# A change to a kernel

A Trainium2 kernel in raw Bass. Each change is traced through the code before it is run; then its result is given, and at the end why.

## The inputs

From the reference program:

~~~python
D_MODEL = 1024
BATCH = 1
SEQ = 128
DEPTH = 2
DEC_BATCH = 1
DEC_SEQ = 128
PAST_LEN = 128
GRID_W = 64
EPS = 1e-6
MIN_GATE = 1e-30
ROPE_BASE = 10000.0
Q_BLOCK = 128
H_DA = 8
DA_QK = 32
DA_V = 64
H_RET = 4
RET_DK = 64
RET_DV = 64
RET_CHUNK = 64
H_HG = 4
HG_DK = 64
HG_DV = 64
HG_CHUNK = 16
D_DA_QK = H_DA * 2 * DA_QK
D_DA_V = H_DA * DA_V
D_RET_QK = H_RET * RET_DK
D_RET_V = H_RET * RET_DV
D_HG_K = H_HG * HG_DK
D_HG_V = H_HG * HG_DV
IN_SPLITS = (D_DA_QK, D_DA_QK, D_DA_V,
             D_RET_QK, D_RET_QK, D_RET_V, D_RET_V,
             D_HG_K, D_HG_K, D_HG_K, D_HG_V, D_HG_V)
D_IN = 2 * D_DA_QK + D_DA_V + 2 * D_RET_QK + 2 * D_RET_V + 3 * D_HG_K + 2 * D_HG_V
D_MIX = D_DA_V + D_RET_V + D_HG_V
N_EXPERTS = 16
N_GROUPS = 4
EXPERTS_PER_GROUP = 4
TOP_K = 2
D_EXPERT = 512
MASKED_SCORE = -2.0
kernel_name = "hybrid_diffusion_prefix_step"
~~~

The reference program's inputs, by name, type and shape:

~~~text
x_prompt: float32 [1, 128, 1024]
x_sample: float32 [1, 128, 1024]
cache_k: float32 [1, 2, 128, 8, 2, 32]
cache_v: float32 [1, 2, 128, 8, 64]
state_ret: float32 [1, 2, 2, 4, 64, 64]
state_hgrn: float32 [1, 2, 2, 4, 64, 64]
c: float32 [1, 1024]
c_ctx: float32 [1024]
w_in: float32 [2, 1024, 3840]
w_out: float32 [2, 1024, 1024]
w_ada: float32 [2, 1024, 6144]
b_ada: float32 [2, 6144]
norm_mix: float32 [2, 1024]
norm_ffn: float32 [2, 1024]
da_qnorm: float32 [2, 32]
da_knorm: float32 [2, 32]
da_lambda: float32 [2, 4, 32]
da_subln: float32 [2, 64]
ret_decay: float32 [2, 2, 4]
ret_norm: float32 [2, 64]
hg_lb: float32 [2, 256]
hg_norm: float32 [2, 64]
w_router: float32 [1024, 16]
router_bias: float32 [16]
w_gate: float32 [2, 16, 1024, 512]
w_up: float32 [2, 16, 1024, 512]
w_down: float32 [2, 16, 512, 1024]
~~~

## The kernel

This version passes the check below. Parts that the changes do not touch are left out, as marked.

~~~python
import itertools
import math
from contextlib import ExitStack
import numpy as np
import concourse.bass as bass
from concourse import mybir
from concourse.alu_op_type import AluOpType as ALU
P = 128
D = 1024
KC = D // P
L = 2
NG = 2
# ... lines 13 to 15 left out
NE, DE = 16, 512
# ... lines 17 to 28 left out
KH = KC // 2
BLK = 512
# ... lines 31 to 39 left out
N_TOK = 2560
LN_LOW = 2.0 ** -60
GRID_W = 64
def host_constants():
# ... lines 44 to 59 left out
    rows = P // GRID_W
# ... lines 61 to 101 left out
class Counts:
# ... lines 103 to 105 left out
        self.last = None
# ... lines 107 to 115 left out
    def before(self, sem, l=None):
        return self.value(sem, f"L{self.l if l is None else l}", 0)
    def of(self, *label, l=None):
        return self.sem(self.find(label, l)[0])
    def at(self, *label, l=None):
        return self.value(*self.find(label, l))
    def makes(self, *label):
        self.last = (label[0], *self.led.made(label[0], label))
        return self.sem(label[0])
    def last_value(self):
        return self.value(*self.last)
    def claim(self, b):
        where, n = self.led.made(f"bank{b}_claim")
        t = self.led.totals
        for w in SECTIONS:
            t[(f"bank{b}_free", w)] = t.get((f"bank{b}_full", w), 0)
        return self.value(f"bank{b}_free", where, n - 1)
    def fills(self, b, *label):
        self.led.made(f"bank{b}_full", label)
        return self.sem(f"bank{b}_full")
    def freed(self, read, *label):
        sem, where, n = self.find(read)
        sem = sem.replace("_full", "_free")
        if label:
            self.led.found[((where, self.led.turn) if where[0] == "T" else where, *label)] = (sem, where, n)
        self.last = (sem, where, n)
        return self.sem(sem)
    def bank(self, *read):
        return int(self.find(read)[0][4])
# ... lines 145 to 150 left out
def build(nc, io, known, final=False):
# ... lines 152 to 158 left out
    with ExitStack() as ctx:
        sems = {}
        def S(name):
            if name not in sems:
                sems[name] = ctx.enter_context(nc.semaphore(name))
            return sems[name]
        def sb(name, *shape):
            return ctx.enter_context(nc.sbuf_tensor(name, [P, *shape], f32))
        ps = ctx.enter_context(nc.psum_tensor("ps", [P, 8, BLK], f32))
        ring = sb("ring", RING, KH, BLK)
        x = sb("x", NG, D)
        proj = sb("proj", NG, N_TOK)
        xs = sb("xs", NG, D)
        hnT = sb("hnT", KC, NG * P)
        modX, modG = sb("modX", BLK), sb("modG", BLK)
        modTs = sb("modT", L, 4, KC, NG)
        C = {}
# ... lines 176 to 199 left out
        wrt, rbias = C["wrt"].rearrange("p (k e) -> p k e", k=KC), C["rbias"]
# ... lines 201 to 207 left out
        stat = sb("stat", NG, 64)
        sq, t1, nsq = sb("sq", D), sb("t1", D), sb("nsq", BLK)
# ... lines 210 to 224 left out
        gt, seatno = sb("gt", NG, NE), sb("seatno", NG, NE)
# ... lines 226 to 231 left out
        rt = sb("rt", 14, NG, NE)
        pf = proj[:].rearrange("p g n -> p (g n)")
        ge, gs, act = (pf[:, i * BLK:(i + 1) * BLK] for i in range(3))
        actT = pf[:, 3 * BLK:4 * BLK].rearrange("p (k s) -> p k s", k=KE)
        xT = pf[:, 4 * BLK:6 * BLK].rearrange("p (k s) -> p k s", k=KC)
        ys = pf[:, 6 * BLK:8 * BLK].rearrange("p (h n) -> p h n", h=2)
        by_group = lambda a: a.rearrange("p (g s) -> p g s", g=NG)
        seat, seatG, picked_token, seatT1 = (by_group(pf[:, 4 * D + i * NG * P:4 * D + (i + 1) * NG * P]) for i in range(4))
        seatT = (by_group(part(modX, 0, NG * P)), seatT1, by_group(part(modX, NG * P, NG * P)))
        gathered_rows = (sq[:].rearrange("p (k q) -> p k q", k=KC), t1[:].rearrange("p (k q) -> p k q", k=KC))
# ... lines 242 to 247 stand in the diff
        zeros = zero[:].bitcast(mybir.dt.bfloat16)
        def flat_slot(s):
            if s < RING:
                return ring[:, s].rearrange("p k n -> p (k n)")
            return (eP[:, 1], wT[:].rearrange("p a n -> p (a n)"), home_qc[:], home_ra[:], home_kd[:])[s - RING]
        kept = {"e0": eP[:, 0], "e1": eP[:, 1], "wT": flat_slot(HOME["wT"]), "kc": home_kc[:], "es": home_es[:],
                "hn": hnT[:].rearrange("p k t -> p (k t)"), "xy": xy[:].rearrange("p a h t -> p (a h t)"), "fa": fa[:]}
        def by_k(s, n):
            return flat_slot(s)[:, 0:KH * n].rearrange("p (k n) -> p k n", n=n)
        def tok(g):
            return slice(g * P, (g + 1) * P)
# ... lines 259 to 272 left out
        w_ada = ap["w_ada"].rearrange("l (p k) (v n) -> p l k v n", k=KC, n=D)
# ... lines 274 to 285 left out
        def _(sp):
# ... lines 287 to 291 left out
            def load(dst_cols, src, s=None):
# ... lines 293 to 300 left out
                sp.dma_start(dst_cols(s), src).then_inc(S(f"slot{s}_loaded"), 16)
# ... lines 302 to 372 left out
        def _(pe):
# ... lines 374 to 376 left out
            def mm(*a, **k):
                ins = nc.tensor.matmul(*a, **k)
                return ins
            def pay(ins):
                if owed:
                    s = owed.pop(0)
                    ins.then_inc(S(f"{s}_spent" if s in KEPT else f"slot{s}_used"), 1)
                return ins
# ... lines 385 to 390 left out
            def sweep(out, lhs, rhs, n, free_group=False):
                for k in range(n):
                    last = mm(out, lhs(k), rhs(k), start=(k == 0), stop=(k == n - 1), skip_group_check=free_group)
                    if k < n - 1:
                        pay(last)
                return last
            def step_pattern(i, d):
                return C["tri"][:, (2 * i + d) * P:(2 * i + d + 1) * P]
            def bank_of_transposes(label, sources, b=None):
                if b is None:
                    b = (0, 3)[n_tr[0] % 2]
                    n_tr[0] += 1
                pe.wait_ge(S(f"bank{b}_free"), c.claim(b))
                for i, src in enumerate(sources):
                    last = nc.tensor.transpose(ps[:, b, i * P:(i + 1) * P], src, C["ident"][:])
                    if i < len(sources) - 1:
                        pay(last)
                last.then_inc(c.fills(b, *label), 1)
            def transposed(stage, rows, g, banks=(None, None)):
                pe.wait_ge(c.of(rows, g), c.at(rows, g))
# ... lines 411 to 413 left out
            def stream_zeros(b, n):
                for _ in range(n):
                    mm(ps[:, b, :], zeros[:, 0:P], zeros[:, 0:BLK], start=True, stop=True, skip_group_check=True)
            def claim_for_norm():
                b = (0, 3)[n_tr[0] % 2]
                n_tr[0] += 1
                pe.wait_ge(S(f"bank{b}_free"), c.claim(b))
                return b
            def normalized_group(stage, factors, g, ahead=None, first=None):
                xv = xs[:, g].rearrange("p (k q) -> p k q", k=KC)
                for h in range(2):
                    b = claim_for_norm() if h or first is None else first
                    if not h and ahead is not None:
                        ahead(b)
                    pe.wait_ge(c.of(factors, g, h), c.at(factors, g, h))
                    for k in range(KH):
                        last = nc.tensor.transpose(ps[:, b, k * P:(k + 1) * P], xv[:, KH * h + k, :], C["ident"][:])
                        if k < KH - 1:
                            pay(last)
                    last.then_inc(c.fills(b, stage + "T", g, h), 1)
            def copied_group(stage, g):
                for h in range(2):
                    pe.wait_ge(c.of(stage + "S", g, h), c.at(stage + "S", g, h))
# ... lines 437 to 440 left out
            def ada_step(l, what, k):
                b = 1
                if k == 0:
                    pe.wait_ge(S(f"bank{b}_free"), c.claim(b))
# ... lines 445 to 451 left out
                if k == KC - 1:
                    last.then_inc(c.fills(b, "ada", l, what), 1)
# ... lines 454 to 458 left out
            for l in range(L):
# ... lines 460 to 462 left out
                def modulation_by_feature(l, norm, b=0):
                    pe.wait_ge(c.of("modX", l, norm), c.at("modX", l, norm))
                    pe.wait_ge(S(f"bank{b}_free"), c.claim(b))
# ... lines 466 to 469 left out
                    last.then_inc(c.fills(b, "modT", l, norm), 1)
# ... lines 471 to 490 left out
                def next_bank():
                    b = next(turn_of_banks)
                    pe.wait_ge(S(f"bank{b}_free"), c.claim(b))
                    return b
                def by_head(name, p, ss):
# ... lines 496 to 504 left out
                    last.then_inc(c.fills(b, "projP", name, p), 1)
                    if p:
                        owed.extend(ss)
                def by_head_and_group(name, p, ss, b):
# ... lines 509 to 521 left out
                    last.then_inc(c.fills(b, "projP", name, p), 1)
                def queries_by_head_pair(ss):
# ... lines 524 to 529 left out
                    last.then_inc(c.fills(b, "projP", "q"), 1)
                    owed.extend(ss)
                def by_head_pair(a, hp, ss, b=None):
# ... lines 533 to 538 left out
                    if hp:
                        last.then_inc(c.fills(b, "projP", "r", a), 1)
# ... lines 541 to 543 left out
                def by_token(name, g, half, ss, b=None):
# ... lines 545 to 549 left out
                    if half:
                        last.then_inc(c.fills(b, "projP", name, g), 1)
# ... lines 552 to 554 left out
                def diagonal(g):
                    pe.wait_ge(c.of("hq"), c.at("hq"))
                    b = 4 + 2 * g
                    pe.wait_ge(S(f"bank{b}_free"), c.claim(b))
                    for h in range(HR):
                        last = mm(ps[:, b, h * P:(h + 1) * P], X[:, h, tok(g)], Y[:, h, tok(g)], start=True, stop=True)
                    last.then_inc(c.fills(b, "hD", g), 1)
                def level(g, lv):
                    b = 4 + 2 * g
                    for r in range(2):
                        pe.wait_ge(S(f"bank{b + r}_free"), c.claim(b + r))
                    pe.wait_ge(c.of("hX", g, lv), c.at("hX", g, lv))
                    pe.wait_ge(c.of("hY", g, lv), c.at("hY", g, lv))
                    for h in range(HR):
                        for r, (keys, queries) in enumerate(((X, Y), (Y, X))):
# ... lines 570 to 573 left out
                            if h == HR - 1:
                                last.then_inc(c.fills(b + r, "hS", g, lv, r), 1)
                            else:
                                pay(last)
                def hg_values(g):
# ... lines 579 to 588 left out
                    last.then_inc(c.fills(b, "ho", g), 1)
# ... lines 590 to 592 left out
                def end_state(i, name, vals):
                    b = 2
                    pe.wait_ge(S(f"bank{b}_free"), c.claim(b))
# ... lines 596 to 598 left out
                    last.then_inc(c.fills(b, name + "state"), 1)
# ... lines 600 to 603 left out
                def da_scores(g, p):
                    nk, nm = 1 + g, 4 // (1 + g)
                    for j in range(4):
                        pe.wait_ge(S(f"bank{4 + j}_free"), c.claim(4 + j))
# ... lines 608 to 611 left out
                    for mi in range(nm):
                        m = p * nm + mi
                        for j in range(4):
# ... lines 615 to 617 left out
                            if mi == nm - 1:
                                last.then_inc(c.fills(4 + j, "score", g, p, j), 1)
# ... lines 620 to 625 left out
                def da_values(g, p):
# ... lines 627 to 637 left out
                    last.then_inc(c.fills(b, "dao", g, p), 1)
                def ret_scores(g):
                    for hl in range(2):
                        pe.wait_ge(S(f"bank{4 + 2 * g + hl}_free"), c.claim(4 + 2 * g + hl))
                    pe.wait_ge(c.of("projS", "r", 0), c.at("projS", "r", 0))
                    pe.wait_ge(c.of("projS", "r", 1), c.at("projS", "r", 1))
                    for hp in range(2):
                        for hl in range(2):
                            q = slice(64 * hl, 64 * hl + 64)
                            last = mm(ps[:, 4 + 2 * g + hl, hp * P:(hp + 1) * P], rkT[q, hp, tok(g)], rqT[q, hp, tok(g)], start=True, stop=True)
                            if hp:
                                last.then_inc(c.fills(4 + 2 * g + hl, "rS", g, hl), 1)
                def ret_values(g):
# ... lines 651 to 661 left out
                    last.then_inc(c.fills(b, "ro", g), 1)
# ... lines 663 to 721 left out
                bank_of_transposes(("ctxkT", 1), [ctxk[:, m * P:(m + 1) * P] for m in range(4)], next(turn_of_banks))
# ... lines 723 to 738 left out
                da_values(1, 0)
                by_token("s", 0, 1, ss, b)
                modulation_by_feature(l, 1, next(turn_of_banks))
                da_weights(1, 1)
                bank_of_transposes(("rkd",), [rkT[:, hp, tok(0)] for hp in range(2)], next(turn_of_banks))
                b = by_token("s", 1, 0, ss)
                ret_values(0)
                by_token("s", 1, 1, ss, b)
                ada_behind("s")
# ... lines 748 to 759 stand in the diff
                out_slots = [[slot(), slot()]]
                copied_group("mix", 0)
                out_of(0, 0)
                out_of(1, 0)
                transposed("mix", "mixed", 1)
                end_state(0, "r", T_RV)
                out_slots.append([slot(), slot()])
                out_of(2, 0)
                out_of(3, 0)
                copied_group("mix", 1)
                out_of(0, 1)
                out_of(1, 1)
# ... lines 772 to 793 stand in the diff
                stream_zeros(2, 9 if l else 7)
                pe.wait_ge(c.of("picks", 0), c.at("picks", 0))
                picked = rt[:, 13]
                mm(ps[:, 2, 0:NG * NE], step_pattern(1, 1), picked.rearrange("p g e -> p (g e)"), start=True, stop=False, skip_group_check=True)
                mm(ps[:, 2, NE:2 * NE], C["ones"][:], picked[:, 0], start=False, stop=True, skip_group_check=True)
                for g in range(NG):
                    last = mm(ps[:, 2, 2 * NE:3 * NE], C["ones"][:], picked[:, g], start=(g == 0), stop=(g == 1), skip_group_check=True)
                last.then_inc(c.fills(2, "ahead"), 1)
                for g in range(NG):
                    for h in range(2):
                        pe.wait_ge(c.of("rowsS", g, h), c.at("rowsS", g, h))
                pe.wait_ge(S("bank0_free"), c.claim(0))
                stream_zeros(0, 5)
                mm(ps[:, 0, :], zeros[:, 0:P], zeros[:, 0:BLK], start=True, stop=True).then_inc(c.fills(0, "idle"), 1)
                mm(ps[:, 0, :], zeros[:, 0:P], zeros[:, 0:BLK], start=True, stop=True).then_inc(S("bank0_free"), 1)
                pe.wait_ge(S("rounds"), l + 2)
                c.cum[l + 1] = count_of_rounds(pe, l + 1)
                with pe.Fori(c.cum[l], c.cum[l + 1]) as r:
# ... lines 812 to 814 left out
                    def gather():
                        led.turn = 0
                        pe.wait_ge(c.of("seat", 0), c.at("seat", 0))
                        for half in range(2):
                            pe.wait_ge(S(f"bank{half}_free"), c.claim(half))
                            for k in range(KH):
                                for g in range(NG):
                                    last = mm(ps[:, half, k * P:(k + 1) * P], rows[:, g, KH * half + k, :], seat[:, g, :], start=(g == 0), stop=(g == 1))
                                    if not (k == KH - 1 and g):
                                        pay(last)
                            last.then_inc(c.fills(half, "xT", half), 1)
                    def scatter(t, h):
# ... lines 827 to 829 left out
                        for g in range(NG):
                            pay(mm(ps[:, 4 + 2 * g + h, :], seatT[t % 3][:, g, :], ys[:, h, :], start=False, stop=False, skip_group_check=True))
# ... lines 832 to 845 left out
                    for t in range(TURNS):
                        led.turn = t
                        for i in range(2):
                            pe.wait_ge(S(f"bank{2 + i}_free"), c.claim(2 + i))
# ... lines 850 to 865 left out
                            last.then_inc(c.fills(2 + i, "gu", i), 1)
# ... lines 867 to 877 left out
                        for h in range(2):
                            pe.wait_ge(S(f"bank{2 + h}_free"), c.claim(2 + h))
                        for half in range(2):
# ... lines 881 to 886 left out
                            for h in range(2):
# ... lines 888 to 895 left out
                                if half:
                                    last.then_inc(c.fills(2 + h, "yP", h), 1)
# ... lines 898 to 909 left out
                for b in range(4, 8):
                    pe.sem_inc(c.fills(b, "y", b - 4), 1)
            assert not owed
        @block.vector
        def _(dve):
            c = Counts(led, S)
            led.where = "start"
            tt, ts, stt = v.tensor_tensor, v.tensor_scalar, v.scalar_tensor_tensor
            step = ["dve_step"]
            def st(ins, *label):
                ins.then_inc(c.makes(*(label or (step[0],))), 1)
                dve.wait_ge(S(c.last[0]), c.last_value())
# ... lines 922 to 939 left out
            for l in range(L):
                c.l = l
                led.where = f"L{l}"
                modT = modTs[:, l]
                def normed(stage, g):
                    dve.wait_ge(c.of(stage + "r", g), c.at(stage + "r", g))
# ... lines 946 to 948 left out
                def modulation_by_feature(l, norm):
                    dve.wait_ge(c.of("modT", l, norm), c.at("modT", l, norm))
# ... lines 951 to 956 left out
                    ins.then_inc(c.freed(("modT", l, norm)), 1)
                    dve.wait_ge(S(c.last[0]), c.last_value())
# ... lines 959 to 962 left out
                def shifted(stage, a, halves):
                    dve.wait_ge(c.of("modS", l, a, l=l - (a == 0)), c.at("modS", l, a, l=l - (a == 0)))
                    for g, h in halves:
                        dve.wait_ge(c.of(stage + "T", g, h), c.at(stage + "T", g, h))
                        b = c.bank(stage + "T", g, h)
                        for k in range(4):
                            kc = 4 * h + k
                            ins = ts(hnT[:, kc, tok(g)], ps[:, b, k * P:(k + 1) * P], modT[:, 2 * a + 1, kc, one(g)], modT[:, 2 * a, kc, one(g)], ALU.mult, ALU.add)
                        ins.then_inc(c.freed((stage + "T", g, h), stage + "S", g, h), 1)
                        dve.wait_ge(S(c.last[0]), c.last_value())
                if l == 0:
                    for h in range(2):
                        dve.wait_ge(c.of("hn1T", 0, h), c.at("hn1T", 0, h))
                        b = c.bank("hn1T", 0, h)
                        v.tensor_copy(hnT[:, KH * h:KH * (h + 1), 0:P], ps[:, b].rearrange("p (k t) -> p k t", k=KH)).then_inc(c.freed(("hn1T", 0, h)), 1)
                        dve.wait_ge(S(c.last[0]), c.last_value())
# ... lines 979 to 1028 left out
                def gates(p):
# ... lines 1030 to 1032 left out
                    ts(E, ps[:, b], -80.0, None, ALU.max).then_inc(c.freed(("projP", "f", p), "zc", p), 1)
                    dve.wait_ge(S(c.last[0]), c.last_value())
# ... lines 1035 to 1046 left out
                def queries():
# ... lines 1048 to 1052 left out
                    for to, at in ((Y, 0), (X, 64)):
                        for hl in range(2):
                            q = slice(64 * hl, 64 * hl + 64)
                            ins = tt(to[at:at + 64].rearrange("p (hp hl) t -> p hl hp t", hl=2)[:, hl], dhd(ps[q, b]), dhd(E[q]), ALU.mult)
                            if to is X and hl:
                                ins.then_inc(c.freed(("projP", "q"), "hq"), 1)
                                dve.wait_ge(S(c.last[0]), c.last_value())
# ... lines 1060 to 1071 left out
                def evac_block(name, g=0):
                    dve.wait_ge(c.of("projP", name, g), c.at("projP", name, g))
                    b = c.bank("projP", name, g)
                    v.tensor_copy(proj[:, g, T_OF[name]:T_OF[name] + BLK], ps[:, b]).then_inc(c.freed(("projP", name, g), "projS", name, g), 1)
                    dve.wait_ge(S(c.last[0]), c.last_value())
                def weights(g, p):
                    s = eslot(g, p)
                    for i in range(2):
                        dve.wait_ge(c.of("wPT", g, p, i), c.at("wPT", g, p, i))
                        v.tensor_copy(wT[:, s, i * BLK:(i + 1) * BLK], ps[:, c.bank("wPT", g, p, i)]).then_inc(c.freed(("wPT", g, p, i), "wT", g, p, i), 1)
                        dve.wait_ge(S(c.last[0]), c.last_value())
                def hg_keys():
                    dve.wait_ge(c.of("hkd"), c.at("hkd"))
                    v.tensor_copy(kd[:, 1].rearrange("p h n -> p (h n)"), ps[:, c.bank("hkd")]).then_inc(c.freed(("hkd",), "hkdS"), 1)
                    dve.wait_ge(S(c.last[0]), c.last_value())
                def diagonal(g):
# ... lines 1088 to 1090 left out
                    tt(A[:, g], ps[:, b].rearrange("p (h t) -> p h t", h=HR), C["ident"][:].rearrange("p (o t) -> p o t", o=1).broadcast_to([P, HR, P]), ALU.mult).then_inc(c.freed(("hD", g)), 1)
                    dve.wait_ge(S(c.last[0]), c.last_value())
                def level(g, lv):
# ... lines 1094 to 1100 left out
                    for r in range(2):
# ... lines 1102 to 1105 left out
                        v.copy_predicated(out=half_blocks(A[:, g], lv, 1 - r), mask=mask, data=ps[:, bank, 0:256].rearrange("p (h n b) -> p h n b", h=HR, b=b)).then_inc(c.freed(("hS", g, lv, r), *lab), 1)
                        dve.wait_ge(S(c.last[0]), c.last_value())
# ... lines 1108 to 1137 left out
                def group_norm(read, n, w, g, at, base):
# ... lines 1139 to 1145 left out
                    tt(out, ps[:, b, 0:m].rearrange("p (h d) -> p h d", h=n), sums.rearrange("p (h o) -> p h o", o=1).broadcast_to([P, n, 64]), ALU.mult).then_inc(c.freed(read), 1)
                    dve.wait_ge(S(c.last[0]), c.last_value())
# ... lines 1148 to 1157 left out
                def query_columns(g):
                    dve.wait_ge(c.of("daqT", g), c.at("daqT", g))
                    v.tensor_copy(qT[:, g], ps[:, c.bank("daqT", g)].rearrange("p (m t) -> p m t", m=4)).then_inc(c.freed(("daqT", g), "qT", g), 1)
                    dve.wait_ge(S(c.last[0]), c.last_value())
# ... lines 1162 to 1184 left out
                def ret_decayed(g):
                    for hl in range(2):
# ... lines 1187 to 1189 left out
                        tt(pick(rA[:, g]), ps[:, 4 + 2 * g + hl, 0:256].rearrange("p (h t) -> p h t", h=2), pick(decT[:]), ALU.mult).then_inc(c.freed(("rS", g, hl), *lab), 1)
                        dve.wait_ge(S(c.last[0]), c.last_value())
# ... lines 1192 to 1232 left out
                st(tt(rqi[:], rqT[:, :, tok(1)].rearrange("p (o h) t -> p o h t", o=1).broadcast_to([P, 2, 2, P]), decin[:], ALU.mult), "rqi", 1)
# ... lines 1234 to 1245 left out
                tt(kd[:, 0].rearrange("p h (r d) -> p h r d", r=2), ps[:, c.bank("rkd"), 0:256].rearrange("p (h o d) -> p h o d", h=HR, o=1).broadcast_to([P, HR, 2, DR]), decend[:].rearrange("p h (r o) -> p h r o", o=1).broadcast_to([P, HR, 2, DR]), ALU.mult).then_inc(c.freed(("rkd",), "rkdS"), 1)
                dve.wait_ge(S(c.last[0]), c.last_value())
                swish("rg", T_RG, (0,))
                gated_norm("ro", rnorm, 0, 24, 512, T_RG, "mixed", 0)
                swish("rg", T_RG, (1,))
                def mixed_columns(g):
                    dve.wait_ge(c.of("mixT", g, 0), c.at("mixT", g, 0))
                    v.tensor_copy(hnT[:, 0:KH, tok(g)], ps[:, c.bank("mixT", g, 0)].rearrange("p (k t) -> p k t", k=KH)).then_inc(c.freed(("mixT", g, 0), "mixS", g, 0), 1)
                    dve.wait_ge(S(c.last[0]), c.last_value())
                da_norm(1, 1)
# ... lines 1256 to 1261 stand in the diff
                    dve.wait_ge(c.of("out", n, g), c.at("out", n, g))
                    tt(t1[:, 0:256], ps[:, 4 + 2 * (n % 2) + g, 0:256], gbuf1[:, g, sl], ALU.mult).then_inc(c.freed(("out", n, g)), 1)
                    dve.wait_ge(S(c.last[0]), c.last_value())
                    lab = ("x1", g) if n == 3 else ("x1_begun", g) if n == 2 else ()
                    st(tt(x[:, g, sl], x[:, g, sl], t1[:, 0:256], ALU.add), *lab)
                for n in range(4):
                    first_residual(n, 0)
                first_residual(0, 1)
                normed("xn2", 0)
                first_residual(1, 1)
                shifted("hn2", 1, ((0, 0),))
# ... lines 1273 to 1280 stand in the diff
                st(ts(rt[:, 3], rt[:, 3], 1.0, None, ALU.add))
                st(v.reciprocal(sc, rt[:, 3]))
                st(tt(sel, sc, rbias[:].rearrange("p (o e) -> p o e", o=1).broadcast_to([P, NG, NE]), ALU.add))
                four = sel.rearrange("p g (q m) -> p (g q) m", m=4)
                sums = rt[:, 3:5].rearrange("p i g e -> p (i g e)")[:, 0:6 * 4 * NG].rearrange("p (q m) -> p q m", m=6)
                st(tt(sums[:, :, 0:4].rearrange("p q (i j) -> p q i j", i=2), four[:, :, 0:2].rearrange("p q (i o) -> p q i o", o=1).broadcast_to([P, 4 * NG, 2, 2]),
                      four[:, :, 2:4].rearrange("p q (o j) -> p q o j", o=1).broadcast_to([P, 4 * NG, 2, 2]), ALU.add))
                st(tt(sums[:, :, 4:6], four[:, :, 0:4:2], four[:, :, 1:4:2], ALU.add))
                st(red(rt[:, 5, :, 0:4], sums.rearrange("p (g q) m -> p g q m", g=NG), ALU.max))
                def first_best(vals, rank, n, pick, tmp):
                    m = stat[:, 0, 0:NG]
                    bc = lambda a: a.rearrange("p (g o) -> p g o", o=1).broadcast_to([P, NG, n])
                    st(red(m, vals, ALU.max))
                    st(tt(tmp, vals, bc(m), ALU.is_equal))
                    st(tt(tmp, tmp, C[rank][:].rearrange("p (o e) -> p o e", o=1).broadcast_to([P, NG, n]), ALU.mult))
                    st(red(m, tmp, ALU.max))
                    st(tt(pick, tmp, bc(m), ALU.is_equal))
                first_best(rt[:, 5, :, 0:4], "rank4", 4, rt[:, 6, :, 0:4], rt[:, 7, :, 0:4])
                grp = rt[:, 6, :, 0:4].rearrange("p g (q o) -> p g q o", o=1).broadcast_to([P, NG, 4, 4])
                st(ts(rt[:, 8, :, 0:4], rt[:, 6, :, 0:4], 2.0, -2.0, ALU.mult, ALU.add))
                st(tt(G4(rt[:, 9]), G4(sel), grp, ALU.mult))
                st(tt(G4(rt[:, 9]), G4(rt[:, 9]), rt[:, 8, :, 0:4].rearrange("p g (q o) -> p g q o", o=1).broadcast_to([P, NG, 4, 4]), ALU.add))
                first_best(rt[:, 9], "rank16", NE, rt[:, 10], rt[:, 11])
                st(stt(out=rt[:, 9], in0=rt[:, 10], scalar=-1e30, in1=rt[:, 9], op0=ALU.mult, op1=ALU.add))
                first_best(rt[:, 9], "rank16", NE, rt[:, 12], rt[:, 11])
                st(tt(rt[:, 13], rt[:, 10], rt[:, 12], ALU.add), "picks", 0)
                st(tt(rt[:, 10], rt[:, 13], sc, ALU.mult))
                st(red(stat[:, 0, 0:NG], rt[:, 10]))
                st(v.reciprocal(stat[:, 0, 2:4], stat[:, 0, 0:NG]))
                st(tt(gt[:], rt[:, 10], stat[:, 0, 2:4].rearrange("p (g o) -> p g o", o=1).broadcast_to([P, NG, NE]), ALU.mult))
                st(ts(rt[:, 9], rt[:, 13], -FAR, FAR, ALU.mult, ALU.add))
                dve.wait_ge(c.of("ahead"), c.at("ahead"))
                st(tt(seatno[:], rt[:, 9], ps[:, 2, 0:NG * NE].rearrange("p (g e) -> p g e", g=NG), ALU.add))
                red(need[:, 0:1], ps[:, 2, 2 * NE:3 * NE], ALU.max).then_inc(c.freed(("ahead",)), 1)
                dve.wait_ge(S(c.last[0]), c.last_value())
                n_over = NG * P // SLOTS
                st(tt(need[:, 1:1 + n_over], C["over"][:], need[:, 0:1].broadcast_to([P, n_over]), ALU.is_lt))
# ... lines 1318 to 1336 left out
                with dve.Fori(c.cum[l], c.cum[l + 1]) as r:
# ... lines 1338 to 1355 left out
                    v.tensor_copy(seatT[1], by_group(both[:, NG * P:2 * NG * P])).then_inc(c.freed(("seatT",), "seatTs"), 1)
                    dve.wait_ge(S(c.last[0]), c.last_value())
                    for t in range(TURNS):
# ... lines 1359 to 1362 left out
                        if t == TURNS - 1:
                            ts(seatno[:], seatno[:], -float(SLOTS), None, ALU.add).then_inc(S("later_seats"), 1)
# ... lines 1365 to 1369 left out
                        tt(gs, ps[:, 2], ge, ALU.mult).then_inc(c.freed(("gu", 0)), 1)
                        dve.wait_ge(S(c.last[0]), c.last_value())
                        dve.wait_ge(c.of("gu", 1), c.at("gu", 1))
                        tt(act, ps[:, 3], gs, ALU.mult).then_inc(c.freed(("gu", 1), "act"), 1)
                        dve.wait_ge(S(c.last[0]), c.last_value())
                        if t + 2 < TURNS:
# ... lines 1376 to 1378 left out
                            v.tensor_copy(seatT[(t + 2) % 3], by_group(ps[:, 1, 0:NG * P])).then_inc(c.freed(("seatT",), "seatTs"), 1)
                            dve.wait_ge(S(c.last[0]), c.last_value())
                            led.turn = t
                        dve.wait_ge(c.of("yP", 1), c.at("yP", 1))
                        v.tensor_copy(ys[:, 1], ps[:, 3]).then_inc(c.freed(("yP", 1), "ys", 1), 1)
                        dve.wait_ge(S(c.last[0]), c.last_value())
# ... lines 1385 to 1387 left out
                for g in range(NG):
                    for h, to in enumerate((first_product[g], nsq[:])):
                        sums = f"round_sums{max(2 * g + h, 1)}"
                        dve.wait_ge(S(sums), c.value(sums, f"A{l}", 0))
                        tt(to, ps[:, 4 + 2 * g + h], gbuf2[:, g, h * BLK:(h + 1) * BLK], ALU.mult).then_inc(c.freed(("y", 2 * g + h), "x2p", g, h), 1)
                        dve.wait_ge(S(c.last[0]), c.last_value())
                    st(tt(x[:, g, BLK:D], x[:, g, BLK:D], nsq[:], ALU.add), "x2", g)
        @block.scalar
        def _(acte):
            c = Counts(led, S)
            led.where = "start"
            def st(ins, *label):
                ins.then_inc(c.makes(*(label or (step[0],))), 1)
                acte.wait_ge(S(c.last[0]), c.last_value())
            act_ = nc.scalar.activation
            step = ["act_step"]
            def ex_(out, in_, scale=1.0, **k):
                return act_(out, in_, AF.Exp, scale=scale, **k)
            def rstd(g, cols_, n, label):
                a = stat[:, g, cols_]
                st(act_(a, a, AF.Ln, bias=epsc[:, 0:1], scale=1.0 / n))
                st(ex_(a, a, -0.5), *label)
            def evac(read, out, *label, fn=None):
                acte.wait_ge(c.of(*read), c.at(*read))
                b = c.bank(*read)
                src = ps[:, b]
                (nc.scalar.copy(out, src) if fn is None else fn(src)).then_inc(c.freed(read, *label), 1)
                acte.wait_ge(S(c.last[0]), c.last_value())
# ... lines 1416 to 1420 left out
            st(ex_(sile[:].rearrange("p g k -> p (g k)"), condT[:].rearrange("p g k -> p (g k)"), -1.0), "sile", 0)
            led.found[(led.where, "sile")] = led.found[(led.where, "sile", 0)]
            acte.wait_ge(c.of("begin_dma"), c.at("begin_dma"))
            for l in range(L):
                c.l = l
                led.where = f"L{l}"
                modT = modTs[:, l]
                def squares(stage):
                    for g in range(NG):
                        acte.wait_ge(S("x2"), c.before("x2") - (NG - 1 - g if l else 0))
                        if l:
# ... lines 1432 to 1442 stand in the diff
                    st(ex_(stat[:, g, 2:3], stat[:, g, 2:3], -0.5), "xn2r", g)
                def store(dst, src, name="stored"):
                    acte.dma_start(dst, src).then_inc(S(name), 16)
                    led.made(name, (name,), 16)
                squares("xn1")
                acte.wait_ge(S("stored"), c.before("stored"))
                if l:
                    acte.wait_ge(S("stored_state"), c.before("stored_state"))
                def modulation(l, what, norm):
# ... lines 1452 to 1460 stand in the diff
                            kc = 4 * h + k
                            ins = act_(hnT[:, kc, P:2 * P], ps[:, b, k * P:(k + 1) * P], AF.Identity, bias=modT[:, 2 * a, kc, 1:2], scale=modT[:, 2 * a + 1, kc, 1:2])
                        ins.then_inc(c.freed((stage + "T", 1, h), stage + "S", 1, h), 1)
                        acte.wait_ge(S(c.last[0]), c.last_value())
                if l == 0:
                    for h in range(2):
                        evac(("hn1T", 1, h), None, fn=lambda src: nc.scalar.copy(hnT[:, KH * h:KH * (h + 1), P:2 * P], src.rearrange("p (k t) -> p k t", k=KH)))
                    modulation(0, "x", 0)
                    acte.wait_ge(c.of("modS", 0, 0), c.at("modS", 0, 0))
                    for k in range(KC):
                        ins = act_(hnT[:, k, P:2 * P], hnT[:, k, P:2 * P], AF.Identity, bias=modT[:, 0, k, 1:2], scale=modT[:, 1, k, 1:2])
# ... lines 1472 to 1474 left out
                    for l_ in range(L):
                        st(ex_(lbin[:, l_], lbt[:, l_]), "lbe", l_)
                    led.found[(led.where, "lbe")] = led.found[(led.where, "lbe", L - 1)]
                else:
                    shifted("hn1", 0)
                def gate_rows(l):
                    if l:
                        acte.wait_ge(c.of("gates_out", l=0), c.at("gates_out", l=0))
                    evac(("ada", l, "g"), modG[:], "gate_rows", l)
                def layer_constants():
# ... lines 1485 to 1488 left out
                    st(ex_(lam[:, 2:4], lam[:, 0:2]), "lamexp", 0)
                    led.found[(led.where, "lamexp")] = led.found[(led.where, "lamexp", 0)]
                    st(ex_(rdec[:], rdec[:]), "rdec", 0)
# ... lines 1492 to 1494 left out
                    for d in range(2):
                        for h in range(HR):
                            lab = ("decT", 0) if (d and h == HR - 1) else ()
                            st(ex_(t1[:, h * P:(h + 1) * P] if d else decT[:, h], C["dist"][:, d * P:(d + 1) * P], rdec[:, d * HR + h:d * HR + h + 1]), *lab)
# ... lines 1499 to 1525 left out
                def exponentials(g, p):
# ... lines 1527 to 1529 left out
                    for j in range(4):
# ... lines 1531 to 1534 left out
                        ins.then_inc(c.freed(("score", g, p, j), *lab), 1)
                        acte.wait_ge(S(c.last[0]), c.last_value())
# ... lines 1537 to 1547 left out
                for p in range(2):
                    acte.wait_ge(c.of("zc", p), c.at("zc", p))
                    st(ex_(e2[:, p], e2[:, p], -1.0), "ze", p)
                acte.wait_ge(c.of("projP", "q"), c.at("projP", "q"))
                acte.wait_ge(c.of("hk", 0), c.at("hk", 0))
                st(ex_(e2[:, 0], ps[:, c.bank("projP", "q")], -1.0), "qe", 0)
# ... lines 1554 to 1563 left out
                evac(("dakT", 0), kTs[:].rearrange("p m t -> p (m t)"), "kT", 0)
# ... lines 1565 to 1568 left out
                evac(("dakT", 1), None, "kT", 1, fn=lambda src: nc.scalar.copy(cT[:, :, 0, :], src.rearrange("p (m t) -> p m t", m=4)))
                evac(("ctxkT", 1), None, "kTc", 1, fn=lambda src: nc.scalar.copy(cT[:, :, 1, :], src.rearrange("p (m t) -> p m t", m=4)))
# ... lines 1571 to 1577 left out
                acte.wait_ge(c.of("projS", "v", 0), c.at("projS", "v", 0))
                store(ap["o_k"][0].rearrange("l t h r d -> t l (h r d)")[:, one(l)].rearrange("t l n -> t (l n)"), proj[:, 0, T_K:T_K + BLK])
                store(ap["o_v"][0].rearrange("l t h d -> t l (h d)")[:, one(l)].rearrange("t l n -> t (l n)"), proj[:, 0, T_V:T_V + BLK])
                weights(1, 1)
                swish("rg", "s", T_RG, (0,))
                squares_of(HR, 24, "ro", 0)
                acte.wait_ge(c.of("projP", "s", 1), c.at("projP", "s", 1))
                st(ex_(swish_of["rg"][:, 1], ps[:, c.bank("projP", "s", 1), 256:512], -1.0), "rg", 1)
                evac_block("s")
# ... lines 1587 to 1592 stand in the diff
                mixed_columns(1)
                end_state(0, "r")
# ... lines 1595 to 1606 stand in the diff
                c.cum[l + 1] = count_of_rounds(acte, l + 1)
                with acte.Fori(c.cum[l], c.cum[l + 1]) as r:
                    c.t = r
                    led.where = f"T{l}"
                    step[0] = "act_turn"
                    def gathered(t):
                        led.turn = t
                        for half in range(2):
                            evac(("xT", half), None, "xTs", half, fn=lambda src: nc.scalar.copy(xT[:, KH * half:KH * (half + 1), :], src.rearrange("p (k s) -> p k s", k=KH)))
                    gathered(0)
                    for t in range(TURNS):
                        led.turn = t
                        acte.wait_ge(c.of("gu", 0), c.at("gu", 0))
                        st(ex_(ge, ps[:, 2], -1.0), "gexp")
                        evac(("actT",), None, "actTs", fn=lambda src: nc.scalar.copy(actT, src.rearrange("p (k s) -> p k s", k=KE)))
# ... lines 1622 to 1624 left out
                        evac(("yP", 0), ys[:, 0], "ys", 0)
# ... lines 1626 to 1628 left out
            for g, name in enumerate(("o_yp", "o_ys")):
# ... lines 1630 to 1635 left out
        def _(pool):
# ... lines 1637 to 1639 left out
            for name, lot in (("cond_dma", [(condT[:], ap["cond"])]),
                              ("begin_dma", [(x[:, 0], ap["x_prompt"][0]), (x[:, 1], ap["x_sample"][0]), (C["begin"][:], ap["begin"])]),
                              ("mod_dma", [(mods[:], ap["mods"])])):
                for dst, src in lot:
                    pool.dma_start(dst, src).then_inc(S(name), 16)
                led.made(name, (name,), 16 * len(lot))
            def put(ins, *label):
                ins.then_inc(c.makes(*label), 1)
                pool.wait_ge(S(c.last[0]), c.last_value())
            def gate_rows(l, a, buf, name):
                for g in range(NG):
                    pool.dma_start(buf[:, g, :], gates_out[l, a, g:g + 1].broadcast_to([P, D])).then_inc(S(name), 16)
# ... lines 1652 to 1683 left out
            for l in range(L):
# ... lines 1685 to 1700 left out
                for dst, src in loads:
                    pool.dma_start(dst, src).then_inc(S("params"), 16)
# ... lines 1703 to 1726 left out
                for a in range(2):
                    for h in range(2):
                        row = 32 * (2 * a + h)
                        pool.dma_start(modG[row:row + NG, :], ap["b_ada"][one(l), (2 + 3 * a) * D + h * BLK:(2 + 3 * a) * D + (h + 1) * BLK].broadcast_to([NG, BLK]), accum_op=ALU.add).then_inc(S("bias"), 16)
# ... lines 1731 to 1766 left out
def laid_out(inputs):
    halves = lambda a, k: a.reshape(*a.shape[:-2], 2, k, P, a.shape[-1]).swapaxes(-3, -2)
# ... lines 1769 to 1802 left out
~~~

## The check

Each version is built for the chip and then run in the instruction-level simulator with its race detector on. The run must end, and the outputs must be finite and agree with the reference within bounds. A version can fail by a data race, a semaphore race, a deadlock, NaN or inf, wrong values, a read of memory that it has not written, or a refusal by the build. The simulator fills memory that was never written with NaN and refuses most reads of bytes that still belong to an earlier tile.

## Change 1, to the kernel above

~~~diff
--- before.py
+++ after.py
@@ -242,6 +242,9 @@
         rows = xs[:].rearrange("p g (k q) -> p g k q", k=KC)
         gbuf1 = xy[:].rearrange("p a h t -> p a (h t)")
         gbuf2 = eP[:].rearrange("p a n -> p (a n)")[:, 0:NG * D].rearrange("p (g n) -> p g n", g=NG)
+        x_columns = proj[:, 1, 0:D].rearrange("p (k t) -> p k t", k=KC)
+        router_scaled = proj[:, 1, D:D + KC * NE].rearrange("p (k e) -> p k e", k=KC)
+        router_shift = proj[:, 1, D + KC * NE:D + (KC + 1) * NE]
         swish_of = {"gg": sq[:, 0:BLK].rearrange("p (g n) -> p g n", g=NG), "rg": sq[:, BLK:D].rearrange("p (g n) -> p g n", g=NG)}
         zero = sb("zero", BLK // 2)
         first_product = (t1[:, 0:BLK], t1[:, BLK:D])
@@ -748,12 +751,20 @@
                 da_values(1, 1)
                 ret_values(1)
                 transposed("mix", "mixed", 0, (6, 7))
+                b = next_bank()
+                pe.wait_ge(c.of("modS", l, 1), c.at("modS", l, 1))
+                sweep(ps[:, b, 0:NE], lambda k: modTs[:, l, 2, k, 1:2].broadcast_to([P, P]), lambda k: wrt[:, k, :], KC).then_inc(c.fills(b, "router_shift"), 1)
                 ada_steps(len(LATER[l]))
-                def out_of(n, g):
+                def out_of(n, g, between=None):
                     ss = out_slots[n // 2]
                     b = 4 + 2 * (n % 2) + g
                     pe.wait_ge(S(f"bank{b}_free"), c.claim(b))
-                    last = sweep(ps[:, b, 0:256], lambda k: hnT[:, k, tok(g)], lambda k: by_k(ss[k // KH], BLK)[:, k % KH, 256 * (n % 2):256 * (n % 2 + 1)], KC)
+                    for k in range(KC):
+                        if k == KH and between is not None:
+                            between()
+                        last = mm(ps[:, b, 0:256], hnT[:, k, tok(g)], by_k(ss[k // KH], BLK)[:, k % KH, 256 * (n % 2):256 * (n % 2 + 1)], start=(k == 0), stop=(k == KC - 1))
+                        if k < KC - 1:
+                            pay(last)
                     last.then_inc(c.fills(b, "out", n, g), 1)
                     if g and n % 2:
                         owed.extend(ss)
@@ -772,22 +783,35 @@
                 normalized_group("hn2", "xn2", 0)
                 end_state(1, "h", T_GI)
                 out_of(2, 1)
-                out_of(3, 1)
-                def scores(g):
-                    copied_group("hn2", g)
-                    return sweep(ps[:, 2, g * NE:(g + 1) * NE], lambda k: hnT[:, k, tok(g)], lambda k: wrt[:, k, :], KC)
+                xk = x[:, 1].rearrange("p (k q) -> p k q", k=KC)
+                def first_columns():
+                    pe.wait_ge(c.of("x1_begun", 1), c.at("x1_begun", 1))
+                    bank_of_transposes(("xcol", 0), [xk[:, k, :] for k in range(0, 4)])
+                    bank_of_transposes(("xcol", 1), [xk[:, k, :] for k in range(4, 6)])
+                out_of(3, 1, first_columns)
                 pe.wait_ge(S("bank2_free"), c.claim(2))
-                scores(0)
-                normalized_group("hn2", "xn2", 1, lambda b: stream_zeros(b, 9))
+                copied_group("hn2", 0)
+                sweep(ps[:, 2, 0:NE], lambda k: hnT[:, k, tok(0)], lambda k: wrt[:, k, :], KC).then_inc(c.fills(2, "router", 0), 1)
+                pe.wait_ge(c.of("x1", 1), c.at("x1", 1))
+                bank_of_transposes(("xcol", 2), [xk[:, k, :] for k in range(6, 8)])
+                pe.wait_ge(c.of("router_scaled"), c.at("router_scaled"))
+                pe.wait_ge(S("bank1_free"), c.claim(1))
+                for k in range(KC):
+                    if k in (0, 4, 6):
+                        pe.wait_ge(c.of("xcolS", k // 3), c.at("xcolS", k // 3))
+                    last = mm(ps[:, 1, 0:NE], x_columns[:, k, :], router_scaled[:, k, :], start=(k == 0), stop=(k == KC - 1))
+                last.then_inc(c.fills(1, "router", 1), 1)
+                normalized_group("hn2", "xn2", 1)
                 for b in range(4, 8):
                     pe.wait_ge(S(f"bank{b}_free"), c.claim(b))
                     mm(ps[:, b, :], zeros[:, 0:P], zeros[:, 0:BLK], start=True, stop=False, skip_group_check=True)
-                scores(1).then_inc(c.fills(2, "router"), 1)
-                def row_bank(g, h):
-                    bank_of_transposes(("rows", g, h), [hnT[:, 4 * h + k, g * P:(g + 1) * P] for k in range(4)])
+                def row_bank(g, h, b=None):
+                    bank_of_transposes(("rows", g, h), [hnT[:, 4 * h + k, g * P:(g + 1) * P] for k in range(4)], b)
                 for h in range(2):
-                    for g in range(NG):
-                        row_bank(g, h)
+                    row_bank(0, h, 2 - h)
+                copied_group("hn2", 1)
+                for h in range(2):
+                    row_bank(1, h)
                 if l + 1 < L:
                     modulation_by_feature(l + 1, 0, 3)
                 pe.wait_ge(S("bank2_free"), c.claim(2))
@@ -1256,6 +1280,7 @@
                 mixed_columns(0)
                 gated_norm("ro", rnorm, 1, 24, 512, T_RG, "mixed", 1)
                 mixed_columns(1)
+                st(tt(router_scaled, wrt, modT[:, 3, :, 1:2].broadcast_to([P, KC, NE]), ALU.mult), "router_scaled")
                 def first_residual(n, g):
                     sl = slice(n * 256, (n + 1) * 256)
                     dve.wait_ge(c.of("gate1"), c.at("gate1"))
@@ -1273,8 +1298,14 @@
                 first_residual(2, 1)
                 shifted("hn2", 1, ((0, 1),))
                 first_residual(3, 1)
+                dve.wait_ge(c.of("xcol", 2), c.at("xcol", 2))
+                v.tensor_copy(x_columns[:, 6:8, :], ps[:, c.bank("xcol", 2), 0:2 * P].rearrange("p (k t) -> p k t", k=2)).then_inc(c.freed(("xcol", 2), "xcolS", 2), 1)
+                dve.wait_ge(S(c.last[0]), c.last_value())
                 normed("xn2", 1)
-                shifted("hn2", 1, ((1, 0),))
+                dve.wait_ge(c.of("router_shiftS"), c.at("router_shiftS"))
+                dve.wait_ge(c.of("router", 1), c.at("router", 1))
+                stt(out=rt[:, 4, 1], in0=ps[:, 1, 0:NE], scalar=stat[:, 1, 2:3], in1=router_shift, op0=ALU.mult, op1=ALU.add).then_inc(c.freed(("router", 1), "logits"), 1)
+                dve.wait_ge(S(c.last[0]), c.last_value())
                 G4 = lambda a: a.rearrange("p g (q e) -> p g q e", e=4)
                 dve.wait_ge(c.of("rexp"), c.at("rexp"))
                 sc, sel = rt[:, 1], rt[:, 2]
@@ -1432,11 +1463,13 @@
                             acte.wait_ge(S("x2a"), c.before("x2a") - (NG - 1 - g))
                         st(act_(sq[:], x[:, g], AF.Square, accum_out=stat[:, g, 2:3]))
                         rstd(g, slice(2, 3), D, (stage + "r", g))
-                def squares_in_parts(g):
+                def squares_in_parts(g, between=None):
                     most = 3 * D // 4
                     acte.wait_ge(c.of("x1_begun", g), c.at("x1_begun", g))
                     st(act_(sq[:, 0:most], x[:, g, 0:most], AF.Square, accum_out=stat[:, g, 3:4]))
                     st(act_(stat[:, g, 3:4], stat[:, g, 3:4], AF.Identity, bias=epsc[:, 0:1], scale=1.0 / D))
+                    if between is not None:
+                        between()
                     acte.wait_ge(c.of("x1", g), c.at("x1", g))
                     st(act_(sq[:, most:D], x[:, g, most:D], AF.Square, accum_out=stat[:, g, 2:3]))
                     st(act_(stat[:, g, 2:3], stat[:, g, 2:3], AF.Ln, bias=stat[:, g, 3:4], scale=1.0 / D))
@@ -1452,9 +1485,9 @@
                     if l and not norm:
                         acte.wait_ge(c.of("modT", 0, 1), c.at("modT", 0, 1))
                     evac(("ada", l, what), modX[:], "modX", l, norm)
-                def shifted(stage, a):
+                def shifted(stage, a, halves=(1,)):
                     acte.wait_ge(c.of("modS", l, a, l=l - (a == 0)), c.at("modS", l, a, l=l - (a == 0)))
-                    for h in (1,):
+                    for h in halves:
                         acte.wait_ge(c.of(stage + "T", 1, h), c.at(stage + "T", 1, h))
                         b = c.bank(stage + "T", 1, h)
                         for k in range(4):
@@ -1587,6 +1620,7 @@
                 squares_of(4, 20, "dao", 1, 1)
                 squares_begun(HR, "ro", 1)
                 mixed_columns(0)
+                evac(("router_shift",), None, "router_shiftS", fn=lambda src: nc.scalar.copy(router_shift, src[:, 0:NE]))
                 squares_ended(HR, 24, "ro", 1)
                 if not l:
                     modulation(l + 1, "x", 0)
@@ -1595,12 +1629,17 @@
                 store_state(0, "o_ret")
                 squares_in_parts(0)
                 end_state(1, "h")
-                squares_in_parts(1)
-                shifted("hn2", 1)
-                evac(("router",), None, "rexp", fn=lambda src: ex_(rt[:, 3].rearrange("p g e -> p (g e)"), src[:, 0:NG * NE], -1.0))
+                def first_columns():
+                    for i, (lo, hi) in enumerate(((0, 4), (4, 6))):
+                        evac(("xcol", i), None, "xcolS", i, fn=lambda src: nc.scalar.copy(x_columns[:, lo:hi, :], src[:, 0:P * (hi - lo)].rearrange("p (k t) -> p k t", k=hi - lo)))
+                squares_in_parts(1, first_columns)
+                evac(("router", 0), None, fn=lambda src: ex_(rt[:, 3, 0], src[:, 0:NE], -1.0))
+                acte.wait_ge(c.of("logits"), c.at("logits"))
+                st(ex_(rt[:, 3, 1], rt[:, 4, 1], -1.0), "rexp")
+                shifted("hn2", 1, (0, 1))
                 acte.wait_ge(c.of("stored"), c.at("stored"))
-                for h in range(2):
-                    for g in range(NG):
+                for g in range(NG):
+                    for h in range(2):
                         evac(("rows", g, h), xs[:, g, h * BLK:(h + 1) * BLK], "rowsS", g, h)
                 store_state(1, "o_hg", "stored_state")
                 acte.wait_ge(S("rounds"), l + 2)
~~~

### Trace

1. Hunks in order.
- Views: `x_columns` = `proj[:, 1, 0:1024]`, `router_scaled` = `proj[:, 1, 1024:1152]`, `router_shift` = `proj[:, 1, 1152:1168]`.
- PE: a "router_shift" sweep into `next_bank()`, lhsT broadcast from `modTs[:, l, 2, k, 1:2]`; `out_of` gains `between`.
- PE: transposes of `x[:, 1]` ("xcol" 0, 1, 2; banks 0/3), "router" 0 in bank 2, "router" 1 in bank 1; `stream_zeros(b, 9)` is removed; group 0 row banks become 2 and 1; `copied_group("hn2", 1)` moves.
- DVE: writes `router_scaled` after `mixed_columns(1)`.
- DVE: copies "xcol" 2; `stt` into `rt[:, 4, 1]` ("logits"); drops `shifted("hn2", 1, ((1, 0),))`.
- ACT: `squares_in_parts` gains `between`; `shifted` gains `halves`.
- ACT: copies `router_shift` after `mixed_columns(0)`.
- ACT: copies "xcol" 0, 1; two Exp into `rt[:, 3]`; shifts both halves of group 1; the row loop becomes g-major.

2. Aliases. In `pf`, group 1 starts at 2560. `x_columns` is pf 2560:3584, over the tail of `xT` (2048:3072) and the head of `ys` (3072:4096); `router_scaled` and `router_shift` (3584:3728) lie in `ys`. `xT` is written in ACT's `gathered`, `ys[:, 0]` after it, both behind ACT's wait on "logits". `ys[:, 1]` is written by DVE after its own `stt`. The expert loop therefore starts after the last read. No memory is added.

3. Do the new writes hit live projection columns of group 1? The offsets `T_OF`, `T_K`, `T_V`, `T_RV`, `T_RG`, `T_GI` are left out, so the tenants of 0:1168 cannot be named.
- `router_scaled`: DVE has passed `mixed_columns(1)`, a wait on "mixT" 1, 0, a PE fill issued after `da_values(1, 1)` and `ret_values(1)`. Matmuls complete in program order (the Trainium skill, "PSUM — Partial Sum Buffer"), so those reads are over. The stores `o_k`, `o_v` read `proj[:, 0]`.
- `router_shift`: the copy waits on the "router_shift" fill, also issued after `da_values(1, 1)` and `ret_values(1)`. DVE's `gated_norm("ro", rnorm, 1, ..., T_RG, ...)` can still be pending then; it would clash only if the gate columns covered 1152:1168, which the printed lines do not show.
- `x_columns`: written after "x1_begun" 1, later than all mixing. `end_state(1, "h", T_GI)` precedes the "xcol" fills on PE.

4. "router_shift" sweep. PE waits on "modS" l, 1 before reading `modTs`. Its maker is in left-out lines; `modulation_by_feature(l, 1, ...)` on PE precedes this point, so its input exists. Shapes: lhsT [128,128] with free step 0, rhs [128,16], out [128,16]. Partitions come from dim 0 and both operands are SBUF fp32. The Trainium skill does not say whether a stationary operand with step 0 is accepted; this stays open as a build risk. Every output row equals the sum over p, k of shift[p,k] times wrt[p,k,e]. Index 2 is the shift, since `shifted` uses `bias=modT[:, 2 * a]` with a = 1. The bank comes from `turn_of_banks`, left out. If it is 6 or 7, the claim waits for the "mixT" 0 copies, which ACT and DVE do in `mixed_columns(0)` before the new evac. The evac frees it before any `out_of` claim needs it: no cycle.

5. `router_scaled` reads `modT[:, 3, :, 1:2]`. DVE's `modulation_by_feature` exists at line 949; its call and the maker of "modS" are left out. PE's wait on "modS" l, 1 precedes the "mixT" 1 fills, and DVE has waited on "mixT" 1, 0, so the read is ordered through PE. Both inputs start at partition 0. PE waits on "router_scaled" before using it.

6. `out_of(3, 1, first_columns)`: b = 4 + 2 + 1 = 7. Trips k = 0..3 accumulate, the transposes go to banks 0/3, then k = 4..7 continue. A `start` clears bits of its own bank only, so bank 7's group survives. The wait "x1_begun" 1 is made by `first_residual(2, 1)`, which needs "out" 2, 1 (already filled) and follows `shifted(((0, 0),))` and `first_residual(1, 1)`. `xk[:, k, :]` covers columns 128k to 128k+127, so k = 0..5 is 0:768, complete at n = 2; k = 6, 7 waits on "x1" 1. DVE's write of 768:1024 is disjoint from the early reads.

7. Claims on banks 0/3. The alternation gives hn2T(0,0) = A, hn2T(0,1) = B, xcol 0 = A, xcol 1 = B, xcol 2 = A, hn2T(1,0) = B, hn2T(1,1) = A.
- xcol 0 needs DVE's `shifted((0,0))`, earlier than "x1_begun" 1.
- xcol 1 needs `shifted((0,1))`, next on DVE after `first_residual(2, 1)` and dependent only on the earlier fill.
- xcol 2 needs ACT's first copy, run in `between` after "x1_begun" 1 and before ACT's wait on "x1" 1.
- DVE copies xcol 2 after `first_residual(3, 1)`, which needs "out" 3, 1, filled before PE waits on "x1" 1.
Each wait points backwards. The copies read 512, 256 and 256 columns, matching what was transposed.

8. Bank 1 matmuls: `k // 3` gives 0, 1, 2 for k = 0, 4, 6, matching the chunk ranges 0:4, 4:6, 6:8. Every chunk is written before it is read. The claim of bank 1 follows the "ada" evacs, earlier on ACT or in left-out lines.

9. Values. The logit for group 1 is rstd times (x against scale times wrt) plus shift against wrt. `stt` computes (`ps` times `stat[:, 1, 2:3]`) plus `router_shift`. Feature order: `hnT[:, k]` came from `xv[:, k, :]` with "(k q)", the same split as `xk`. This holds if `normed` multiplies by rstd only; lines 946 to 948 are left out. `normed("xn2", 1)` waits on "xn2r" 1, so the scalar is ready. One PSUM input, one SBUF input: legal. `rt[:, 4]` is overwritten by `sums` only after the wait on "rexp", and `stat[:, 0, ...]` writes touch group 0 alone.

10. "rexp" now comes from `st` as its own semaphore, after the evac of "router" 0 on ACT, which waits on its own increment. Both halves of `rt[:, 3]` are written before DVE reads. `normalized_group("hn2", "xn2", 1)` needs `normed`, ahead of the `stt`; "router" 1 is filled before it.

11. Removed waits: `scores(0)` carried `copied_group("hn2", 0)`, kept; `scores(1)` carried `copied_group("hn2", 1)`, now before `row_bank(1, h)`. "hn2S" 1, 0 and 1, 1 are both made by ACT's `shifted(..., (0, 1))`. The removed zero stream carried no semaphore.

12. Rows. `row_bank(0, 0, 2)` claims bank 2, freed by the "router" 0 evac; `row_bank(0, 1, 1)` claims bank 1, freed by the `stt`. Group 1 rows take B, A, freed by ACT's shifts. ACT evacuates in the order (0,0), (0,1), (1,0), (1,1), as PE fills. Writes to `xs[:, 0]` follow PE's reads of it through the fills; `xs[:, 1]` likewise. The later `claim(2)` waits for rows (0,0), done before ACT waits on "rounds". Does `modulation_by_feature(l + 1, 0, 3)` block? Bank 3 is freed by ACT's group 1 row evac, which depends on no later PE work.

13. Weighing. No printed line gives a certain fault. Possible ones, by order met: refusal of the step-0 stationary operand; a clash of `router_shift` or `router_scaled` with unseen projection columns; rounding differences flipping an expert pick. The riskiest new access is ACT's write of `router_shift` into `proj[:, 1, 1152:1168]`; against PE it is closed by the evac's `acte.wait_ge(c.of(*read), c.at(*read))` on a fill issued after `ret_values(1)`. The forecast is that the version passes.

Verdict before the run: it passes the check (chance of passing: 72 in 100).

### Result

The version passed the check.

## Why change 1 passed

A near version failed with a data race:

~~~text
PsumBankConflict: PSUM bank conflict (core 0): DVE READ(ps) and the earlier Activation READ(ps) both use PSUM bank 2, partitions 0-31, and nothing orders them: the earlier instruction is Activation instruction #136 and engine DVE is only synchronized with Activation instructions through #135.
Prior Instruction I-7607 : ACT Activation wait:S[bank2_full]>=16 out=[dt.float32@rt_set+96:[[448, 128], [1, 16]]] in=[dt.float32@ps_set+1024:[[4096, 128], [1, 16]], 0, -1, 0] func=ActivationFunctionType.Exp  update:S[act_step]++1
[cut]
~~~

From that version to this one:

~~~diff
--- before.py
+++ after.py
@@ -792,13 +792,14 @@
                 pe.wait_ge(S("bank2_free"), c.claim(2))
                 copied_group("hn2", 0)
-                sweep(ps[:, 2, 0:NE], lambda k: hnT[:, k, tok(0)], lambda k: wrt[:, k, :], KC)
+                sweep(ps[:, 2, 0:NE], lambda k: hnT[:, k, tok(0)], lambda k: wrt[:, k, :], KC).then_inc(c.fills(2, "router", 0), 1)
                 pe.wait_ge(c.of("x1", 1), c.at("x1", 1))
                 bank_of_transposes(("xcol", 2), [xk[:, k, :] for k in range(6, 8)])
                 pe.wait_ge(c.of("router_scaled"), c.at("router_scaled"))
+                pe.wait_ge(S("bank1_free"), c.claim(1))
                 for k in range(KC):
                     if k in (0, 4, 6):
                         pe.wait_ge(c.of("xcolS", k // 3), c.at("xcolS", k // 3))
-                    last = mm(ps[:, 2, NE:2 * NE], x_columns[:, k, :], router_scaled[:, k, :], start=(k == 0), stop=(k == KC - 1))
-                last.then_inc(c.fills(2, "router"), 1)
+                    last = mm(ps[:, 1, 0:NE], x_columns[:, k, :], router_scaled[:, k, :], start=(k == 0), stop=(k == KC - 1))
+                last.then_inc(c.fills(1, "router", 1), 1)
                 normalized_group("hn2", "xn2", 1)
                 for b in range(4, 8):
@@ -808,5 +809,5 @@
                     bank_of_transposes(("rows", g, h), [hnT[:, 4 * h + k, g * P:(g + 1) * P] for k in range(4)], b)
                 for h in range(2):
-                    row_bank(0, h, 1 + h)
+                    row_bank(0, h, 2 - h)
                 copied_group("hn2", 1)
                 for h in range(2):
@@ -1303,6 +1304,7 @@
                 normed("xn2", 1)
                 dve.wait_ge(c.of("router_shiftS"), c.at("router_shiftS"))
-                dve.wait_ge(c.of("router"), c.at("router"))
-                st(stt(out=rt[:, 4, 1], in0=ps[:, 2, NE:2 * NE], scalar=stat[:, 1, 2:3], in1=router_shift, op0=ALU.mult, op1=ALU.add), "logits")
+                dve.wait_ge(c.of("router", 1), c.at("router", 1))
+                stt(out=rt[:, 4, 1], in0=ps[:, 1, 0:NE], scalar=stat[:, 1, 2:3], in1=router_shift, op0=ALU.mult, op1=ALU.add).then_inc(c.freed(("router", 1), "logits"), 1)
+                dve.wait_ge(S(c.last[0]), c.last_value())
                 G4 = lambda a: a.rearrange("p g (q e) -> p g q e", e=4)
                 dve.wait_ge(c.of("rexp"), c.at("rexp"))
@@ -1632,9 +1634,7 @@
                         evac(("xcol", i), None, "xcolS", i, fn=lambda src: nc.scalar.copy(x_columns[:, lo:hi, :], src[:, 0:P * (hi - lo)].rearrange("p (k t) -> p k t", k=hi - lo)))
                 squares_in_parts(1, first_columns)
-                acte.wait_ge(c.of("router"), c.at("router"))
-                st(ex_(rt[:, 3, 0], ps[:, 2, 0:NE], -1.0))
+                evac(("router", 0), None, fn=lambda src: ex_(rt[:, 3, 0], src[:, 0:NE], -1.0))
                 acte.wait_ge(c.of("logits"), c.at("logits"))
-                ex_(rt[:, 3, 1], rt[:, 4, 1], -1.0).then_inc(c.freed(("router",), "rexp"), 1)
-                acte.wait_ge(S(c.last[0]), c.last_value())
+                st(ex_(rt[:, 3, 1], rt[:, 4, 1], -1.0), "rexp")
                 shifted("hn2", 1, (0, 1))
                 acte.wait_ge(c.of("stored"), c.at("stored"))
~~~

The tightest place is the reading of the two router results. Two engines read them: ACT takes Exp of group 0's logits out of PSUM, and DVE runs the `stt` on group 1's. The deciding rule is in the Trainium skill, "PSUM — Partial Sum Buffer": two engines on one bank and quadrant collide, reads against reads and disjoint columns included. The message applies the same rule.

In the near version both results sat in bank 2, at `ps[:, 2, 0:NE]` and `ps[:, 2, NE:2 * NE]`, and both readers waited on the one fill "router", neither on the other's read. The printed prior instruction is ACT's 16-column Exp into `rt`, waiting on `bank2_full`. The DVE read is cut from the message; the printed lines leave only the `stt`, which had no wait on ACT's increment, since DVE's later printed reads of bank 2 stand behind its wait on "rexp", which ACT made after that Exp.

This version sends group 1 to `ps[:, 1, 0:NE]` behind `pe.wait_ge(S("bank1_free"), c.claim(1))`, so each bank has one reader, which also frees it. Before the change, ACT alone read both groups in bank 2.

`row_bank(0, h, 2 - h)` then claims bank 2 after ACT's `evac(("router", 0), ...)` and bank 1 after the `stt`'s `c.freed(("router", 1), "logits")`. DVE's later read of bank 2 for "ahead" follows a PE claim that comes after both.

On a chip. No chip run of this version is shown, and a pass in the simulator leaves that open.

The trace in hindsight. The forecast was right, but no step asked whether ACT's Exp and DVE's `stt` share a bank; steps 8 and 12 only recorded banks 1 and 2 and their frees. Step 13 named `router_shift` as riskiest instead.

Step 12's "Group 1 rows take B, A" holds: seven claims ran A, B, A, B, A, B, A, and the group 0 rows name their own banks, so the next two are B, A. Step 9 is loose: `sums` covers 48 columns, `rt[:, 3]` and `rt[:, 4, 0]`, and never reaches `rt[:, 4, 1]`. 

Steps 3, 4, 5, 8 and 9 rested on left-out lines. The run settles, for build and simulator only, the step-0 lhsT, the `proj` aliases and the expert picks.

To carry over. When one PSUM result is split between ScalarE and VectorE readers, check that they use different banks or quadrants, or that one is ordered after the other's completion. A shared wait on the fill does not order them, and disjoint columns do not help.
